# A change to a kernel

A Trainium2 kernel in raw Bass. Each change is traced through the code before it is run; then its result is given, and at the end why.

## The inputs

From the reference program:

~~~python
D_MODEL = 1024
BATCH = 1
SEQ = 256
DEPTH = 1
CHUNK = 64
Q_BLOCK = 128
SB_HEAD_DIM = 64
SB_HEADS = (D_MODEL // 2) // SB_HEAD_DIM
SB_WIDTH = SB_HEADS * SB_HEAD_DIM
GLA_HEADS = 4
GLA_DV = (D_MODEL // 2) // GLA_HEADS
GLA_DK = GLA_DV // 2
GLA_VWIDTH = GLA_HEADS * GLA_DV
GLA_KWIDTH = GLA_HEADS * GLA_DK
GLA_GATE_RANK = 16
GLA_TAU = 16.0
MIX_WIDTH = SB_WIDTH + GLA_VWIDTH
D_FF = 2816
CONV_WIDTH = 3
N_MOD = 6
EPS = 1e-6
IN_SPLITS = (SB_WIDTH, SB_WIDTH, SB_WIDTH,
             GLA_KWIDTH, GLA_KWIDTH, GLA_VWIDTH,
             GLA_VWIDTH, GLA_GATE_RANK)
IN_WIDTH = sum(IN_SPLITS)
DEPTH_2 = 2
N_A = DEPTH_2 // 2
N_B = DEPTH_2 - N_A
N_MEM = 256
HEAD_DIM = 64
RWKV_HEADS = 12
RWKV_DIM = RWKV_HEADS * HEAD_DIM
MEM_HEADS = 4
MEM_DIM = MEM_HEADS * HEAD_DIM
MIX_WIDTH_2 = RWKV_DIM + MEM_DIM
DECAY_LORA = 64
AAA_LORA = 64
MV_LORA = 32
GATE_LORA = 128
RWKV_IN = 3 * RWKV_DIM + DECAY_LORA + AAA_LORA + GATE_LORA
A_IN = RWKV_IN + MEM_DIM
MLA_HEADS = 12
def setup_inputs(seed=0):
    out = dict(first_inputs(seed))
    for name, value in second_inputs(seed + 1).items():
        if name != "x":
            out[name + "_2"] = value
    return out
def setup_inputs(seed=0):
    import zlib
    import numpy as np
    out = dict(_drawn_inputs(seed))
    spreads = {}
    factors = {'g_gla_out': 4.715,
     'g_norm2': 2.838,
     'b_conv': 5.502,
     'mem_norm_g_2': 8.0,
     'a_decay_up_2': 3.223,
     'a_lnx_g_2': 5.925,
     'a_lnx_b_2': 4.498,
     'a_norm2_g_2': 3.463,
     'kv_norm_g_2': 8.0,
     'kv_latent_g_2': 8.0,
     'b_norm1_g_2': 8.0,
     'b_q_norm_g_2': 8.0,
     'b_norm2_g_2': 4.748,
     'final_norm_g_2': 2.854}
    for name, (base, spread) in spreads.items():
        noise = np.random.default_rng([zlib.crc32(name.encode()), seed]).standard_normal(out[name].shape)
        drawn = base * np.exp(spread * noise) if base else spread * noise
        out[name] = __import__('jax').numpy.asarray(drawn.astype(out[name].dtype))
    for name, factor in factors.items():
        out[name] = (out[name] * factor).astype(out[name].dtype)
    return out
~~~

## The kernel

This version passes the check below. Parts that the changes do not touch are left out, as marked.

~~~python
import itertools
import math
from contextlib import ExitStack
import numpy as np
import concourse.bass as bass
from concourse import mybir
F = mybir.dt.float32
R = mybir.dt.float32r
I32 = mybir.dt.int32
ALU = mybir.AluOpType
ACT = mybir.ActivationFunctionType
AX = mybir.AxisListType.X
P = 128
T = 256
# ... lines 15 to 17 left out
NSPLIT = 3
# ... lines 19 to 50 left out
def constants():
# ... lines 52 to 72 left out
    half = 16
    inv = (np.float32(10000.0) ** (-np.arange(half, dtype=np.float32) / np.float32(half))).astype(np.float32)
# ... lines 75 to 112 left out
class Sig:
    def __init__(self, sem, step=1):
        self.sem, self.step, self.now, self.value, self.final = sem, step, 0, {}, False
    def tick(self, key):
        self.now += self.step
        assert self.value.setdefault(key, self.now) == self.now, key
        return self.sem, self.step
    def at(self, key):
        return self.sem, self.value[key] if self.final else self.value.get(key, 1)
# ... lines 122 to 131 left out
MUL, ADD, SUB, MAX, MIN = ALU.mult, ALU.add, ALU.subtract, ALU.max, ALU.min
def build(nc, A, outs):
    ctx = ExitStack()
    with ctx:
        sigs = []
        def sig(name, step=1):
            s = Sig(ctx.enter_context(nc.semaphore(name)), step)
            sigs.append(s)
            return s
        def sb(name, shape, dt=F, scope=ctx, side=None):
            return scope.enter_context(nc.sbuf_tensor(name, shape, dt, side=side))
        d_par, d_con0, d_con, d_x = (sig(f"landed_{n}", 16) for n in ("par", "con0", "con", "x"))
        d_mem, d_wfg = [sig(f"landed_mem{i}", 16) for i in range(4)], sig("landed_wfg", 16)
        d_mkv0 = [sig(f"landed_mkv0_{i}", 16) for i in range(4)]
        d_mkv = [sig(f"landed_mkv{i}", 16) for i in range(1, 4)]
        d_up, d_pos, d_out = (sig(f"landed_{n}", 16) for n in ("up", "pos", "out"))
        d_raw = [sig(f"landed_raw{i}", 16) for i in range(NRAW)]
        hi_made, lo_made = sig("w_hi_made"), sig("w_lo_made")
        chunk_done = sig("chunk_multiplied")
        mkv_done = sig("memory_chunk_multiplied")
        ada_done = sig("ada_chunk_scaled")
        evac_a, evac_v = sig("evacuated_by_act"), sig("evacuated_by_dve")
        h_hi_made, h_lo_made = sig("h_hi_made"), sig("h_lo_made")
        x_made = sig("x_made")
        sq_a, sq_v = sig("square_by_act"), sig("square_added_by_dve")
        rs_p, rs_a = sig("mean_by_pe"), sig("rs_by_act")
        ub_v = sig("scaled_by_dve")
        misc_pool, misc_a, misc_v = sig("const_by_pool"), sig("const_by_act"), sig("const_by_dve")
        ada_p = sig("ada_summed_by_pe")
        mod_v, mod_a = sig("mod_by_dve"), sig("mod_by_act")
        sb_p, sb_a, sb_v = sig("stick_by_pe"), sig("stick_by_act"), sig("stick_by_dve")
        gla_p, gla_a, gla_v = sig("gla_by_pe"), sig("gla_by_act"), sig("gla_by_dve")
        mem_a = sig("mem_by_act")
        up_a, up_v, m_hi_a, m_lo_v = sig("up_by_act"), sig("up_by_dve"), sig("m_hi_made"), sig("m_lo_made")
        down_p = sig("down_by_pe")
        in_a, in_v = sig("rwkv_in_by_act"), sig("rwkv_in_by_dve")
        fr_p, fr_a, fr_v = sig("front_by_pe"), sig("front_by_act"), sig("front_by_dve")
        bk_p, bk_a, bk_v = sig("back_by_pe"), sig("back_by_act"), sig("back_by_dve")
        at_p, at_a, at_v = sig("att_by_pe"), sig("att_by_act"), sig("att_by_dve")
        b_p, b_a, b_v = sig("mla_by_pe"), sig("mla_by_act"), sig("mla_by_dve")
        rope_a, rope_v = sig("rope_by_act"), sig("rope_by_dve")
        vec = sb("vec", [P, NVEC])
        con = sb("con", [P, NCON])
        raw = [sb(f"raw{i}", [P, SLOT]) for i in range(NRAW)]
        sb("pad_low", [P, 32])
        split = []
        for i, n in enumerate((0, 0, 0, 32, 32, 0)):
            if n:
                sb(f"pad_w{i}", [P, n])
            split.append(sb(f"whi{i}" if i < NSPLIT else f"wlo{i - NSPLIT}", [P, SLOT], R))
        hi_s, lo_s = split[0:NSPLIT], split[NSPLIT:2 * NSPLIT]
        X = sb("X", [P, 8, T])
# ... lines 184 to 188 left out
        h_hi = sb("h_hi", [P, 8, T], R, hx, "right")
        h_lo = sb("h_lo", [P, 8, T], R, hx, "right")
        ub = sb("ub", [P, 8, T])
        rs_t = sb("rs_t", [P, T])
        ssb = sb("ssb", [P, 3, T])
        adac = sb("adac", [P, 2, 2, P])
        masks = sb("masks", [P, 7, P], R)
# ... lines 196 to 208 left out
        bank = [two_banks[i // 2][:, 512 * (i % 2):512 * (i % 2) + 512] for i in range(8)]
# ... lines 210 to 217 left out
        def v2(b, n=2):
            return b[:, :].rearrange("p (a t) -> p a t", a=n)
# ... lines 220 to 225 left out
        def sp_chunk(sp, n):
            name, i = order[n]
            w = CHUNKS[name][1]
            if n >= NRAW:
                m = n - NRAW
                if order[m][0] == "ada":
                    sp.wait_ge(*ada_done.at(order[m][1]))
                else:
                    sp.wait_ge(*lo_made.at(split_k[order[m]]))
            sp.dma_start(raw[n % NRAW][:, 0:w], A[name][i]).then_inc(*d_raw[n % NRAW].tick(n))
# ... lines 236 to 241 left out
        def act_split(act, k):
# ... lines 243 to 249 left out
            if order[n] in ROTARY:
                for to, of in TWICE:
                    x = act.activation(by_128(hi_s[k % NSPLIT])[:, :, to], by_96(raw[n % NRAW])[:, :, of], ACT.Copy)
# ... lines 253 to 255 left out
        def dve_split(dve, k):
# ... lines 257 to 262 left out
            if order[n] in ROTARY:
                for to, of in TWICE:
                    x = dve.tensor_tensor(by_128(lo_s[s])[:, :, to], by_96(raw[n % NRAW])[:, :, of],
# ... lines 266 to 270 left out
        def pe_chunk(pe, name, i, b, xhi, xlo, nk, m=P, per=2, tok_major=False, first=None,
                     by_tile=(), run=8, beside=None):
            k = split_k[name, i]
            hi, lo = hi_s[k % NSPLIT], lo_s[k % NSPLIT]
# ... lines 275 to 277 left out
            if by_tile:
                for o, (n, kt) in enumerate(by_tile):
                    a, x = (lo if n == 1 else hi), (xlo if n == 2 else xhi)
# ... lines 281 to 284 left out
                    for j in range(n_j):
                        sp = o == len(by_tile) - 1 and j == n_j - 1
                        i_ = pe.matmul(b[0:m, j * T:(j + 1) * T], a[:, kt * step + j * m:kt * step + j * m + m],
                                       x[:, kt, :], start=o == 0 and j == 0, stop=sp)
                        if sp:
# ... lines 290 to 293 left out
            for n, (a, x) in enumerate(((hi, xhi), (lo, xhi), (hi, xlo))):
# ... lines 295 to 311 left out
                for j in range(n_j):
                    for kt in range(nk):
                        if first is not None and j == 0 and n != 1:
                            first(pe, n, kt)
                        st = n == 0 and j == 0 and kt == 0
                        sp = n == 2 and j == n_j - 1 and kt == nk - 1
# ... lines 318 to 329 left out
        def done_at(name, i):
            return chunk_done.at(split_k[name, i])
# ... lines 332 to 339 left out
        def dve_square(dve, tag, kt):
            if 1 <= kt <= 6:
# ... lines 342 to 344 left out
                dve.tensor_tensor(ssb[:, 0, :], ssb[:, 0, :], ssb[:, 1, :], ADD).then_inc(*sq_v.tick((tag, kt)))
        def x2_buffer(j):
            return ub[:, j, :]
        def act_square_x2(act, kt):
# ... lines 349 to 351 left out
            act.activation(x2_buffer(j), X[:, kt, :], ACT.Square, scale=V("g_final", kt)).then_inc(*sq_a.tick(("x2", kt)))
        def dve_square_x2(dve, kt):
            if 1 <= kt <= 6:
# ... lines 355 to 357 left out
                dve.tensor_tensor(x2_buffer(0), x2_buffer(0), x2_buffer(1), ADD).then_inc(*sq_v.tick(("x2", kt)))
# ... lines 359 to 382 left out
        def dve_scale(dve, tag, kt, src, gains, rs):
            dve.scalar_tensor_tensor(out=ub[:, kt, :], in0=src[:, kt, :], scalar=gains[:, kt:kt + 1], in1=rs,
                                     op0=MUL, op1=MUL).then_inc(*ub_v.tick((tag, kt)))
        def act_shift(act, tag, shift):
            for kt in range(8):
                act.wait_ge(*ub_v.at((tag, kt)))
# ... lines 389 to 457 left out
        def dve_ada(dve, i):
# ... lines 459 to 488 left out
            dve.tensor_tensor(z[0], z[0], z[1], ADD).then_inc(*ada_done.tick(i))
# ... lines 490 to 499 left out
        def dve_mod(dve, o, n, plus, key):
# ... lines 501 to 505 left out
            x.then_inc(*mod_v.tick(key))
# ... lines 507 to 518 left out
        def dve_square8(dve, tag):
            q = squares[tag]
            dve.wait_ge(*sq_a.at((tag, 1)))
            dve.tensor_tensor(q[:, 0:4, :], q[:, 0:4, :], q[:, 4:8, :], ADD).then_inc(*sq_v.tick((tag, 0)))
            dve.wait_ge(*sq_v.at((tag, 0)))
            dve.tensor_tensor(q[:, 0:2, :], q[:, 0:2, :], q[:, 2:4, :], ADD).then_inc(*sq_v.tick((tag, 1)))
# ... lines 525 to 536 left out
        def pe_mkv(pe, c):
            w, b = mkv_w[c], bank[c % 2]
            if c == 0:
                turns = [(j, 2 * part + kt) for part in range(4) for j in range(2) for kt in range(2)]
            else:
                pe.wait_ge(*d_mkv[c - 1].at(0))
                turns = itertools.product(range(2), range(8))
# ... lines 544 to 560 left out
        def act_evac1(act, c):
            name, i = ONE[c]
            b = bank[c % 2]
            if name == "w_in" and i >= 10:
                g = gg[:, 2 * (i - 10):2 * (i - 10) + 2, :]
                act.wait_ge(*done_one(c))
                act.activation(g, v2(b), ACT.Exp, scale=-1.0).then_inc(*evac_a.tick((name, i, "exp")))
# ... lines 568 to 570 left out
                act.activation(g, g, ACT.Exp, scale=-1.0).then_inc(*evac_a.tick((name, i, "sig")))
# ... lines 572 to 592 left out
            act.activation(to, v2(b), ACT.Copy, scale=scale).then_inc(*evac_a.tick((name, i)))
        def dve_evac1(dve, c):
# ... lines 595 to 599 left out
            if name[:3] == "mkv":
                dve.wait_ge(*rs_a.at("mem"))
                to = mkA if name == "mkv_a" else mkB
                dve.tensor_tensor(to[:, :, :], v2(b), bc(rs_m, 2, T), MUL).then_inc(*evac_v.tick((name, i)))
            elif name == "w_gf":
                dve.tensor_copy(gf, b[0:16, 0:T]).then_inc(*evac_v.tick((name, i)))
            elif i == 7:
                dve.tensor_copy(gk[:, :, :], v2(b)).then_inc(*evac_v.tick((name, i)))
            else:
                g = gg[:, 2 * (i - 10):2 * (i - 10) + 2, :]
                dve.wait_ge(*evac_a.at((name, i, "sig")))
                dve.tensor_tensor(g, v2(b), g, MUL).then_inc(*evac_v.tick((name, i)))
# ... lines 612 to 656 left out
        def dve_z(dve, p):
            s = p % NW
            dve.wait_ge(*sb_a.at(("ln", p)))
            dve.scalar_tensor_tensor(out=sW[s][:, :, :], in0=zpair(p), scalar=0.0, in1=sW[s][:, :, :], op0=MAX,
                                     op1=ADD).then_inc(*sb_v.tick(("max", p)))
# ... lines 662 to 694 left out
        def dve_gate(dve):
            dve.wait_ge(*gla_p.at("gate"))
            for j in range(2):
                dve.tensor_scalar(g1[:, j, :], GA[:, j * T:j * T + T], V("b_fg2", j), None,
                                  ADD).then_inc(*gla_v.tick(("bias", j)))
# ... lines 700 to 709 left out
        def dve_scan(dve):
# ... lines 711 to 715 left out
            dve.tensor_tensor_scan(g2f, rmask[:, 0:512], g1f, 0.0, MUL, ADD).then_inc(*gla_v.tick("cum"))
# ... lines 717 to 751 left out
        def dve_kv(dve, p):
# ... lines 753 to 755 left out
            for c in range(4):
                src = (GA, GB)[c % 2][:, (c // 2) * 256:(c // 2) * 256 + 256]
                if c == 0:
                    dve.tensor_copy(S1[:, p, 0, :], src).then_inc(*gla_v.tick(("S", p, 0)))
                else:
                    dve.wait_ge(*gla_v.at(("S", p, c - 1)))
                    dve.scalar_tensor_tensor(out=S1[:, p, c, :], in0=S1[:, p, c - 1, :],
                                             scalar=gdec[:, p * 4 + c:p * 4 + c + 1], in1=src, op0=MUL,
                                             op1=ADD).then_inc(*gla_v.tick(("S", p, c)))
# ... lines 765 to 775 left out
        def dve_go(dve, par):
            dve.wait_ge(*gla_a.at(("sq", par)))
            dve.tensor_copy(og[:, par:4:2, :], v2((GA, GB)[par])).then_inc(*gla_v.tick(("og", par)))
        gsq = [g2, g1]
        def act_gsq(act, par):
            act.wait_ge(*gla_p.at("o"))
            act.activation(gsq[par][:, :, :], v2((GA, GB)[par]), ACT.Square).then_inc(*gla_a.tick(("sq", par)))
# ... lines 783 to 787 left out
        def act_grs(act, par):
            g = gsq[par][:, :, :]
            act.wait_ge(*gla_p.at(("sq", par)))
            act.activation(g, v2((GA, GB)[par]), ACT.Ln, bias=C("eps"), scale=1.0 / 128).then_inc(*gla_a.tick(("ln", par)))
# ... lines 792 to 828 left out
        def act_one(act):
# ... lines 830 to 845 left out
            act.wait_ge(*ub_v.at(("n1", 4)))
# ... lines 847 to 893 left out
        def dve_one(dve):
# ... lines 895 to 903 left out
            for kt in range(0, 8, 4):
                dve.tensor_tensor(ub[:, kt:kt + 4, :], X[:, kt:kt + 4, :], bc(rs_t[:, :], 4, T),
                                  MUL).then_inc(*ub_v.tick(("n1", kt)))
# ... lines 907 to 918 left out
            for kt in range(8):
# ... lines 920 to 922 left out
                dve.tensor_scalar(ub[:, kt, :], ub[:, kt, :], mod[:, 8 + kt:9 + kt], mod[:, kt:kt + 1], MUL,
                                  ADD).then_inc(*ub_v.tick(("h1", kt)))
                dve.wait_ge(*ub_v.at(("h1", kt)))
# ... lines 926 to 1051 left out
        GATE1, GATE2 = mod[:, 16:24], mod[:, 40:48]
# ... lines 1053 to 1065 left out
        def act_residual(act, name, then=None):
            for i in range(4):
                if i == 0 and name == "w_out":
                    act.wait_ge(*ada_p.at(17))
                if i == 3 and then is not None:
                    act.wait_ge(*done_at(name, 3))
                    for kt in range(8):
                        act_gain1(act, then[0], kt, X, then[1], x_made.at((name, kt)))
                for f in (2 * i, 2 * i + 1):
                    act.wait_ge(*x_made.at((name, f)))
                    act_square(act, name, f, X[:, f, :])
                if i < 3 or then is not None:
                    act_split(act, split_k[name, i] + 3)
        def act_residual_a(act):
            def squares(*fs):
                for f in fs:
                    act.wait_ge(*x_made.at(("a_out", f)))
                    act_square(act, "a_out", f, X[:, f, :])
# ... lines 1084 to 1087 left out
            act.wait_ge(*done_at("a_out", 3))
            for kt in range(8):
                act_gain1(act, "nf2", kt, X, V("a_g2", 0, 8), x_made.at(("a_out", kt)))
            squares(4, 5, 6, 7)
            act_split(act, split_k["a_out", 3] + 3)
        def dve_residual_a(dve):
            def tiles(i):
                dve.wait_ge(*done_at("a_out", i))
                for j in range(2):
                    f = 2 * i + j
                    dve.tensor_tensor(X[:, f, :], res_bank("a_out", i)[:, j * T:j * T + T], X[:, f, :],
                                      ADD).then_inc(*x_made.tick(("a_out", f)))
# ... lines 1100 to 1108 left out
            for kt in range(8):
                dve_gain1(dve, "nf2", kt, X, V("a_g2", 0, 8))
# ... lines 1111 to 1113 left out
        def dve_residual(dve, name, then=None):
            for i in range(4):
                dve.wait_ge(*done_at(name, i))
                for j in range(2):
                    f = 2 * i + j
                    src = res_bank(name, i)[:, j * T:j * T + T]
                    if name == "w_out":
                        dve.scalar_tensor_tensor(out=X[:, f, :], in0=src, scalar=GATE1[:, f:f + 1], in1=X[:, f, :],
                                                 op0=MUL, op1=ADD).then_inc(*x_made.tick((name, f)))
                    else:
                        dve.tensor_tensor(X[:, f, :], src, X[:, f, :], ADD).then_inc(*x_made.tick((name, f)))
                if i == 3 and then is not None:
                    for kt in range(8):
                        dve_gain1(dve, then[0], kt, X, then[1])
# ... lines 1128 to 1130 left out
                    dve_square(dve, name, f)
                if name == "w_out" and i == 3:
                    dve_split(dve, split_k[name, 2] + 3)
                    return
                if name != "w_out" or i != 2:
                    dve_split(dve, split_k[name, i] + 3)
                else:
                    dve.wait_ge(*ada_p.at(19))
                    dve_mod(dve, 32, 8, True, "scale2")
                    dve_mod(dve, 24, 8, False, "shift2")
                    dve.wait_ge(*mod_v.at("scale2"))
                    dve.tensor_tensor(mod[:, 32:40], mod[:, 32:40], V("g_norm2", 0, 8), MUL).then_inc(*mod_v.tick("gain2"))
                    dve.wait_ge(*mod_v.at("gain2"))
        wait_bank = {"w_out": lambda pe, i: (wait_evac1(pe, N1 - 4 + i) if i > 1 else pe.wait_ge(*sb_a.at(("w", 2))))}
# ... lines 1145 to 1152 stand in the diff
        DOWN = {"w_up": "w_down", "a_gu": "a_down", "b_gu": "b_down"}
        BEFORE = {"w_up": "w_out", "a_gu": "a_out", "b_gu": "b_out"}
        GAIN = {"a_gu": "a_g2", "b_gu": "b_g2"}
        def pe_ffn(pe, tag, up):
            before = BEFORE[up]
            if up == "w_up":
                pe_spin(pe, bank[5], 3)
                pe_mean(pe, before, bank[4])
                pe_spin(pe, bank[5], 4)
            for i in range(22):
                b = bank[i % 4]
                if i < 4:
                    r = RBANK.get(before, (0, 1, 2, 3)).index(i)
                    pe.wait_ge(*x_made.at((before, 2 * r + 1)))
                elif up == "w_up":
# ... lines 1168 to 1172 left out
                if up == "w_up" and i % 4 == 2 and 2 < i <= 18:
                    pe_ada(pe, 19 + i // 4)
                if i == 0 and up != "w_up":
                    pe_mean(pe, before, bank[4])
            down = DOWN[up]
            for f in range(8):
                b = bank[4 + f % 4]
                if f >= 4:
                    pe.wait_ge(*x_made.at(("down" + tag, f - 4)))
                elif f == 0:
                    pe.wait_ge(*rs_a.at(before))
                elif f == 3 and up == "w_up":
                    pe.wait_ge(*mod_v.at("gate2"))
                for half in range(2):
# ... lines 1187 to 1207 stand in the diff
            before = BEFORE[up]
            if up == "w_up":
                act_rs(act, before, bank[4])
                act_shift(act, "n" + tag, mod[:, 24:32])
                act_split(act, split_k["w_out", 3] + 3)
            for i in range(24):
                if i < 22:
                    b, z = bank[i % 4], u[i % NU]
                    if up == "w_up":
                        act.wait_ge(*done_at(up, i))
                        if i >= NU:
                            act.wait_ge(*m_lo_v.at((tag, i - NU)))
                        for j in range(2):
                            f = i + 22 * j
# ... lines 1222 to 1233 left out
                if i >= 2:
# ... lines 1235 to 1237 left out
                    act.activation(m_hi[:, i - 2, :], u[(i - 2) % NU][:, 0, :], ACT.Copy).then_inc(*m_hi_a.tick((tag, i - 2)))
            down = DOWN[up]
            for f in range(8):
                for half in range(2):
                    act_split(act, split_k[down, 2 * f + half] + 3)
                if then is not None:
                    if f == 0:
                        act.wait_ge(*done_at(up, 21))
                        if tag == "f1":
                            act.wait_ge(*misc_v.at("g12"))
                    act_gain1(act, then[0], f, X, then[1], x_made.at(("down" + tag, f)))
                act.wait_ge(*x_made.at(("down" + tag, f)))
                act_square(act, "down" + tag, f, X[:, f, :])
                if tag == "f1":
                    act_square_x2(act, f)
        def dve_ffn(dve, tag, up, then=None):
            before = BEFORE[up]
            if up == "w_up":
                dve.wait_ge(*rs_a.at(before))
                for kt in range(8):
                    dve_scale(dve, "n" + tag, kt, X, mod[:, 32:40], rs_t[:, :])
                dve_shift(dve, "n" + tag, mod[:, 24:32])
                dve_split(dve, split_k["w_out", 3] + 3)
            for i in range(24):
                if i < 22:
                    b, z = bank[i % 4], u[i % NU]
                    if up == "w_up":
                        for j in (1, 0):
                            f = i + 22 * j
                            dve.wait_ge(*up_a.at((tag, "tap2", i, j)))
                            dve.scalar_tensor_tensor(out=z[:, j, 1:T], in0=b[:, j * T:j * T + T - 1],
                                                     scalar=V("w_conv1", f), in1=z[:, j, 1:T], op0=MUL,
                                                     op1=ADD).then_inc(*up_v.tick((tag, "tap1", i, j)))
                        for j in (1, 0):
                            f = i + 22 * j
                            dve.wait_ge(*up_v.at((tag, "tap1", i, j)))
                            x = dve.scalar_tensor_tensor(out=z[:, j, 2:T], in0=b[:, j * T:j * T + T - 2],
                                                         scalar=V("w_conv0", f), in1=z[:, j, 2:T], op0=MUL, op1=ADD)
                        x.then_inc(*up_v.tick((tag, "tap0", i)))
                    else:
                        dve.wait_ge(*done_at(up, i))
                        if i == 0:
                            dve.wait_ge(*rs_a.at(before))
                        dve.tensor_tensor(z[:, 1, :], b[:, 0:T], rs_t[:, :], MUL).then_inc(*up_v.tick((tag, "rs", i)))
# ... lines 1282 to 1286 left out
                        dve.tensor_tensor(g12[:, :], V("g_final", 0, 8), V("a_g1", 0, 8), MUL).then_inc(*misc_v.tick("g12"))
                        dve_mod(dve, 40, 8, True, "gate2")
                        dve.wait_ge(*mod_v.at("gate2"))
                        dve.wait_ge(*misc_v.at("g12"))
                if 1 <= i < 23:
                    z, b = u[(i - 1) % NU], bank[(i - 1) % 4]
                    dve.wait_ge(*up_a.at((tag, "silu", i - 1)))
                    other = z[:, 0, :] if up == "w_up" else b[:, T:2 * T]
                    dve.tensor_tensor(z[:, 0, :], other, z[:, 1, :], MUL).then_inc(*up_v.tick((tag, "mul", i - 1)))
                if i >= 2:
                    dve.wait_ge(*m_hi_a.at((tag, i - 2)))
                    dve.tensor_tensor(m_lo[:, i - 2, :], u[(i - 2) % NU][:, 0, :], m_hi[:, i - 2, :].bitcast(F),
                                      SUB).then_inc(*m_lo_v.tick((tag, i - 2)))
            down = DOWN[up]
            for f in range(8):
                b = bank[4 + f % 4]
                dve_split(dve, split_k[down, 2 * f] + 3)
# ... lines 1304 to 1313 stand in the diff
                    dve_gain1(dve, then[0], f, X, then[1])
                dve_split(dve, split_k[down, 2 * f + 1] + 3)
                if then is not None and f < 7:
                    dve_gain1(dve, then[0], f, X, then[1])
                dve_square(dve, "down" + tag, f)
                if tag == "f1":
                    dve_square_x2(dve, f)
        class Head:
            def __init__(self, key, S, cp, st, rows):
                self.key, self.S, self.cp, self.rows, self.n = key, S, cp, rows, rows[1].stop
                self.mx, self.sums, self.inv = st[:, 0:2], st[:, 2:4], st[:, 4:6]
        ALL_KEYS, CAUSAL = (slice(0, 256), slice(256, 512)), (slice(0, 128), slice(128, 384))
        def qk_mem(q, mk, h):
            r0 = 64 * (h % 2)
            return q[r0:r0 + 64, h // 2, :], mk[r0:r0 + 64, h // 2, :]
        def pe_scores_mem(pe, hd, q, k):
            a, b = hd.rows
            pe.matmul(hd.S[:, a], q[:, 0:P], k, start=True, stop=False)
            pe.matmul(hd.S[:, b], q[:, P:T], k, start=False, stop=True).then_inc(*at_p.tick((hd.key, "s")))
        def dve_maxima(dve, hd):
            dve.wait_ge(*at_p.at((hd.key, "s")))
            for j, w in enumerate(hd.rows):
                x = dve.reduce_max(hd.mx[:, j:j + 1], hd.S[:, w], AX, negate=True)
            x.then_inc(*at_v.tick((hd.key, "max")))
        def act_weights(act, hd, before=None):
            act.wait_ge(*at_v.at((hd.key, "max")))
            if before is not None:
                act.wait_ge(*at_p.at((before.key, "o")))
# ... lines 1342 to 1344 left out
            x.then_inc(*at_a.tick((hd.key, "p")))
        def dve_normed(dve, hd):
            dve.wait_ge(*at_a.at((hd.key, "p")))
            dve.reciprocal(hd.inv, hd.sums).then_inc(*at_v.tick((hd.key, "inv")))
            dve.wait_ge(*at_v.at((hd.key, "inv")))
            for j, w in enumerate(hd.rows):
                x = dve.tensor_scalar(hd.cp[:, w], hd.cp[:, w], hd.inv[:, j:j + 1], None, MUL)
            x.then_inc(*at_v.tick((hd.key, "norm")))
        def pe_turn_q(pe, hd):
            pe.wait_ge(*at_v.at((hd.key, "norm")))
# ... lines 1355 to 1362 left out
            x.then_inc(*at_p.tick((hd.key, "t")))
        def act_turned(act, hd):
            act.wait_ge(*at_p.at((hd.key, "t")))
            act.activation(hd.cp[:, 0:hd.n], hd.S[:, 0:hd.n], ACT.Copy).then_inc(*at_a.tick((hd.key, "t")))
        def pe_weighted(pe, hd, o, v):
            rest = o if hd.rows is ALL_KEYS else o[:, P:T]
            pe.matmul(o, v[:, 0, :], hd.cp[:, 0:T], start=True, stop=False)
            pe.matmul(rest, v[:, 1, :], hd.cp[:, T:hd.n], start=False, stop=True).then_inc(*at_p.tick((hd.key, "o")))
# ... lines 1371 to 1429 left out
        def sp_up(sp):
            sp.wait_ge(*x_made.at(("downf1", 7)))
            sp.dma_start(upda[:, :], A["up_da"]).then_inc(*d_up.tick("da"))
            sp.dma_start(upg[:, :], A["up_g"]).then_inc(*d_up.tick("g"))
# ... lines 1434 to 1437 left out
        def dve_ain(dve, n):
            i = A_IN[n]
            b = ABANK[n]
            dve.wait_ge(*done_at("a_in", n))
            if i == 10:
                dve.scalar_tensor_tensor(out=qm[:, :, :], in0=v2(b), scalar=0.125, in1=bc(rs_t[:, :], 2, T), op0=MUL,
# ... lines 1444 to 1447 left out
            dve.tensor_tensor(ssb[:, 0:2, :], v2(b), bc(rs_t[:, :], 2, T), MUL).then_inc(*in_v.tick(("z", n)))
# ... lines 1449 to 1456 left out
        def act_lora(act):
# ... lines 1458 to 1460 left out
            act.activation(lo2[:, 1, :], lo2[:, 1, :], ACT.Sigmoid).then_inc(*in_a.tick("sig"))
        def dve_shift_token(dve, n):
# ... lines 1463 to 1465 left out
            for j in range(2):
# ... lines 1467 to 1469 left out
                dve.scalar_tensor_tensor(out=o[:, 1:T], in0=ssb[:, j, 0:T - 1], scalar=V("mu", f), in1=o[:, 1:T],
                                         op0=MUL, op1=ADD).then_inc(*in_v.tick(("p", i, j)))
# ... lines 1472 to 1481 left out
        def pe_front(pe, q, s):
            at, rt, b, k, v, t, sg, cu = front_of(q)
            if s == "up":
                pe.wait_ge(*in_a.at("sig"))
# ... lines 1486 to 1507 left out
        def act_front(act, q, s):
# ... lines 1509 to 1548 left out
            if s == "norm":
                act.wait_ge(*fr_p.at((q, "sq")))
                act.activation(t, v2(FA), ACT.Ln, bias=C("tiny")).then_inc(*fr_a.tick((q, "ln")))
# ... lines 1552 to 1625 left out
        def pe_back(pe, q, s):
# ... lines 1627 to 1630 left out
            X, E, XV, Re = blocks(at), blocks(k), blocks(b), k
# ... lines 1632 to 1774 left out
        def act_back(act, q, s):
# ... lines 1776 to 1798 left out
            if s == "N1":
                act.wait_ge(*bk_p.at((q, s)))
                act.activation(b, v2(A[:, 0:512]), ACT.Ln, bias=C("lnx_eps"), scale=1.0 / 64).then_inc(*bk_a.tick((q, "ln")))
                act.wait_ge(*bk_a.at((q, "ln")))
                act.activation(b, b, ACT.Exp, scale=-0.5).then_inc(*bk_a.tick((q, s)))
        def dve_back(dve, q, s):
# ... lines 1805 to 1807 left out
            X = blocks(at)
# ... lines 1809 to 1815 left out
            if s == "D":
                dve.wait_ge(*bk_v.at((q, "lv1")))
                dve.tensor_tensor(D, D, bc(C("id64"), 8, CH), ADD).then_inc(*bk_v.tick((q, s)))
# ... lines 1819 to 1825 left out
            if s[0] == "a":
                dve.wait_ge(*bk_p.at((q, s)))
                dve.tensor_tensor(eight(X), halves_of(A), mask8(LEVELS[int(s[1])]), MUL).then_inc(*bk_v.tick((q, s)))
            if s[0] == "b":
                dve.wait_ge(*bk_p.at((q, s)))
                dve.tensor_tensor(in_turn(D), halves_of(B), in_turn(D), ADD).then_inc(*bk_v.tick((q, s)))
# ... lines 1832 to 1834 left out
            if s == "X3":
                dve.wait_ge(*bk_p.at((q, s)))
                dve.tensor_tensor(by_parity(k), halves_of(A), by_parity(rt), ADD).then_inc(*bk_v.tick((q, s)))
            if s == "X4":
# ... lines 1839 to 1845 left out
                dve.tensor_tensor(QT.rearrange("p (c j) f -> p c j f", j=2),
                                  two[:, :, 256:384].rearrange("p c (j f) -> p c j f", f=CH),
                                  C("id64").rearrange("p (c j f) -> p c j f", c=1, j=1).to_broadcast([P, 2, 2, CH]),
                                  ADD).then_inc(*bk_v.tick((q, s)))
# ... lines 1850 to 1857 left out
            if s == "N0":
                dve.wait_ge(*bk_p.at((q, s)))
                dve.scalar_tensor_tensor(out=rt, in0=v2(B[:, 0:512]), scalar=-1.0 / 64, in1=rt, op0=MUL,
                                         op1=ADD).then_inc(*bk_v.tick((q, s)))
            if s == "N1":
# ... lines 1863 to 1866 left out
                for j in range(2):
                    n = 2 * q + j
                    dve.scalar_tensor_tensor(out=rt[:, j, :], in0=rt[:, j, :], scalar=V("lnx_g", n), in1=t[:, j, :],
                                             op0=MUL, op1=ADD).then_inc(*bk_v.tick((q, "bonus", j)))
                dve.wait_ge(*bk_v.at((q, "bonus", 1)))
                dve.wait_ge(*bk_p.at((q, "gate")))
                dve.tensor_tensor(rt, rt, v2(B[:, 512:1024]), MUL).then_inc(*bk_v.tick((q, "N2")))
        def pe_mem(pe, h, phase):
            hd = headsA[h]
            if phase == "scores":
                if h < 2:
                    pe.wait_ge(*in_v.at(("z", 0)))
                else:
                    pe.wait_ge(*at_a.at((headsA[h - 2].key, "t")))
# ... lines 1881 to 1883 left out
            else:
                pe.wait_ge(*at_a.at((hd.key, "t")))
# ... lines 1886 to 1893 left out
        def act_mem_pair(act, z):
            act.wait_ge(*at_p.at((headsA[2 * z + 1].key, "o")))
# ... lines 1896 to 2185 left out
        def dve_a(dve):
# ... lines 2187 to 2194 left out
            def root():
                dve.wait_ge(*rs_a.at("x2"))
                dve.tensor_tensor(rs_t[:, :], rs1, rs2, MUL).then_inc(*in_v.tick("rs"))
# ... lines 2198 to 2219 left out
            dve.tensor_scalar(oma[:, :], V("k_a", 0, 6), -1.0, 1.0, MUL, ADD).then_inc(*misc_v.tick("oma"))
# ... lines 2221 to 2363 left out
        turns = sb("turns", [P, T], F, sc)
# ... lines 2365 to 2380 left out
        def sp_pos(sp):
            sp.wait_ge(*x_made.at(("downf2", 7)))
            sp.dma_start(posi[:, :], A["pos"].partition_broadcast(P)).then_inc(*d_pos.tick(0))
# ... lines 2384 to 2386 left out
        def pe_scores(pe, s):
            hd = headsB[s]
            if s >= 3:
                pe.wait_ge(*at_a.at((headsB[s - 3].key, "t")))
# ... lines 2391 to 2401 left out
            pe.matmul(hd.S[:, 0:384], M_ID, M_IL, start=False, stop=True).then_inc(*at_p.tick((hd.key, "s")))
        def pe_values(pe, s):
            hd = headsB[s]
            pe.wait_ge(*at_a.at((hd.key, "t")))
# ... lines 2406 to 2412 left out
        def act_mix_b(act, n):
            f = tile_b(n)
            act.wait_ge(*at_p.at((("B", 2 * n + 1), "o")))
            act.wait_ge(*done_at("kv_down", 1))
# ... lines 2417 to 2422 left out
        def dve_angle(dve):
# ... lines 2424 to 2428 left out
            dve.tensor_scalar(turns[:, :], posf[:, :], C("per"), C("turn"), MUL, ADD).then_inc(*rope_v.tick("turns"))
            dve.wait_ge(*rope_v.at("turns"))
            dve.tensor_scalar(turns[:, :], turns[:, :], MAGIC, None, ADD).then_inc(*rope_v.tick("up"))
            dve.wait_ge(*rope_v.at("up"))
            dve.tensor_scalar(turns[:, :], turns[:, :], MAGIC, None, SUB).then_inc(*rope_v.tick("whole"))
        def dve_reduced(dve):
            dve.wait_ge(*rope_v.at("whole"))
            for n, part in enumerate((PI_A, PI_B, PI_C)):
                dve.scalar_tensor_tensor(out=posf[:, :], in0=turns[:, :], scalar=-part, in1=posf[:, :], op0=MUL,
                                         op1=ADD).then_inc(*rope_v.tick(("less", n)))
                dve.wait_ge(*rope_v.at(("less", n)))
            dve.tensor_scalar(posf[:, :], posf[:, :], C("phase"), None, ADD).then_inc(*rope_v.tick("phase"))
# ... lines 2441 to 2446 left out
        def dve_table(dve):
            dve.wait_ge(*rope_a.at("sin"))
            dve.tensor_scalar(qtab[ROPE, :], ktab[ROPE, :], QK_SCALE, None, MUL)
            dve.tensor_scalar(qtab[0:64, :], ktab[0:64, :], 0.0, QK_SCALE, MUL, ADD).then_inc(*rope_v.tick("table"))
# ... lines 2451 to 2478 left out
        def dve_scaled(dve, tag):
            n, o, _ = LAT[tag]
            dve.wait_ge(*rs_a.at(tag))
            for j in range(n):
                dve.scalar_tensor_tensor(out=ub[:, o + j, :], in0=ct[:, j, :],
                                         scalar=V("lat_g" if tag == "lat" else "qn_g", j), in1=rs_l[:, :], op0=MUL,
                                         op1=MUL).then_inc(*ub_v.tick((tag, j)))
        def act_part(act, tag):
            n, o, _ = LAT[tag]
            for j in range(n):
                act.wait_ge(*ub_v.at((tag, j)))
                act.activation(c_hi[:, o + j, :], ub[:, o + j, :], ACT.Copy).then_inc(*b_a.tick((tag, "hi", j)))
        def dve_part(dve, tag):
            n, o, _ = LAT[tag]
            for j in range(n):
                dve.wait_ge(*b_a.at((tag, "hi", j)))
                dve.tensor_tensor(c_lo[:, o + j, :], ub[:, o + j, :], c_hi[:, o + j, :].bitcast(F),
                                  SUB).then_inc(*b_v.tick((tag, "lo", j)))
        def wait_c(tag):
            def first(pe, n, kt):
                if n == 0:
                    pe.wait_ge(*b_a.at((tag, "hi", kt)))
                else:
                    pe.wait_ge(*b_v.at((tag, "lo", kt)))
            return first
        def act_bevac(act, c):
            name, i = BCH[c]
            b = BBANK[c]
            act.wait_ge(*done_at(name, i))
# ... lines 2508 to 2512 left out
        def dve_bevac(dve, c):
            name, i = BCH[c]
            b = BBANK[c]
            dve.wait_ge(*done_at(name, i))
            if c < 5:
                dve.wait_ge(*rs_a.at("downf2"))
            if c == 0:
                dve.tensor_tensor(ct[:, 0:2, :], v2(b), bc(rs_t[:, :], 2, T), MUL).then_inc(*b_v.tick(("evac", c)))
            elif c == 1:
                dve.tensor_tensor(kr[ROPE, :], b[ROPE, 0:T], rs_t[ROPE, :], MUL).then_inc(*b_v.tick(("evac", c)))
# ... lines 2523 to 2528 left out
            elif name == "b_in":
                dve.tensor_tensor(ct[:, 2 * i - 2:2 * i, :], v2(b), bc(rs_t[:, :], 2, T), MUL).then_inc(*b_v.tick(("evac", c)))
            else:
                dve.wait_ge(*rope_v.at("table"))
                dve.tensor_tensor(qc[:, 2 * i:2 * i + 2, :], v2(b), bc(qtab[:, :], 2, T), MUL).then_inc(*b_v.tick(("evac", c)))
# ... lines 2534 to 2653 left out
        def act_b(act):
            def gain():
                act.wait_ge(*done_at("a_down", 15))
# ... lines 2657 to 2876 left out
        def sp_mkv(sp, c):
            name, i = ONE[c]
            sp.dma_start(mkv_w[c], A[name][i]).then_inc(*d_mkv[c - 1].tick(0))
        def sp_program(sp):
            sp.dma_start(vec[:, :], A["vecs"]).then_inc(*d_par.tick(0))
            for n in range(len(order)):
                if n == 0:
                    for h in range(4):
                        t2, c2 = slice(2 * h, 2 * h + 2), slice(512 * h, 512 * h + 512)
                        sp.dma_start(mem[:, t2, :], A["memT"][:, t2, :]).then_inc(*d_mem[h].tick(0))
                        sp.dma_start(mkv_w[0][:, c2], A["mkv_a"][0][:, c2]).then_inc(*d_mkv0[h].tick(0))
                if n == 2:
                    sp.dma_start(con[:, 0:NFIRST], A["cons"][:, 0:NFIRST]).then_inc(*d_con0.tick(0))
                    sp_mkv(sp, 1)
                    sp.dma_start(X[:, :, :], A["xT"]).then_inc(*d_x.tick(0))
# ... lines 2892 to 2895 left out
                if order[n] == WHEN_CON:
                    sp.dma_start(con[:, NFIRST:NCON], A["cons"][:, NFIRST:NCON]).then_inc(*d_con.tick(0))
                    sp.dma_start(wfg[:, :], A["w_fg2"]).then_inc(*d_wfg.tick(0))
# ... lines 2899 to 2903 left out
            for j in range(4):
                sp.wait_ge(*x_made.at(("out", 2 * j + 1)))
                sp.dma_start(outs[:, 2 * j:2 * j + 2, :], X[:, 2 * j:2 * j + 2, :]).then_inc(*d_out.tick(j))
            sp.wait_ge(*d_out.at(3))
# ... lines 2908 to 3031 left out
~~~

## The check

Each version is built for the chip and then run in the instruction-level simulator with its race detector on. The run must end, and the outputs must be finite and agree with the reference within bounds. A version can fail by a data race, a semaphore race, a deadlock, NaN or inf, wrong values, a read of memory that it has not written, or a refusal by the build. The simulator fills memory that was never written with NaN and refuses most reads of bytes that still belong to an earlier tile. The race detector takes semaphore waits and drains, with what follows from them, as order. Queue order serves between TensorE's matmuls and transposes, except in the row-tile case below; on another engine it does not order a compute instruction's write after an earlier compute instruction's read, whatever the distance. It also counts as data races, when nothing orders them, two engines on one PSUM bank and 32-partition quadrant, reads included; two matmuls from different row tiles of one tiling mode into one bank and quadrant; and two Pool instructions in which different Q7 cores both read or both write the same 16 partitions, the cores being counted from each operand's start partition. A wait on an engine's compute instruction covers its earlier compute instructions. Most reads of SBUF or PSUM bytes last written under another tensor's name are refused, padding included.

## Change 1, to the kernel above

~~~diff
--- before.py
+++ after.py
@@ -1145,8 +1145,8 @@
         mix_of = {"w_out": (mm_hi, mm_lo)}
         sc.close()
         s2 = ExitStack()
-        m_hi = sb("m_hi", [P, 22, T], R, s2)
-        m_lo = sb("m_lo", [P, 22, T], R, s2)
+        gated = sb("gated", [P, 2, 22, T], R, s2)
+        m_hi, m_lo = gated[:, 0, :, :], gated[:, 1, :, :]
         NU = 4
         u = [sb(f"u{i}", [P, 2, T], F, s2) for i in range(NU)]
         s2.close()
@@ -1187,21 +1187,26 @@
                     k = split_k[down, 2 * f + half]
                     hi, lo = hi_s[k % NSPLIT], lo_s[k % NSPLIT]
                     pe.wait_ge(*hi_made.at(k))
-                    if f == 0 and half == 1:
-                        turns = [(n, kt) for kt in range(11) for n in range(3)]
+                    if f == 0:
+                        turns = [(n, kt) for kt in range(11) for n in range(2)]
+                    elif f < 7:
+                        turns = [(n, kt) for kt in range(11) for n in range(2)]
                     else:
                         turns = [(n, kt) for n in range(3) for kt in range(11)]
                     for o, (n, kt) in enumerate(turns):
-                        a, x = (lo if n == 1 else hi), (m_lo if n == 2 else m_hi)
+                        g = 11 * half + kt
+                        w = (lo if n == 1 else hi)[:, kt * P:kt * P + P]
                         if n == 1:
                             pe.wait_ge(*lo_made.at(k))
                         if f == 0 and n == 0:
-                            pe.wait_ge(*m_hi_a.at((tag, 11 * half + kt)))
-                        if f == 0 and n == 2:
-                            pe.wait_ge(*m_lo_v.at((tag, 11 * half + kt)))
+                            pe.wait_ge(*m_hi_a.at((tag, g)))
+                            pe.wait_ge(*m_lo_v.at((tag, g)))
                         last = o == len(turns) - 1
-                        x_ = pe.matmul(b[:, 0:T], a[:, kt * P:kt * P + P], x[:, 11 * half + kt, :],
-                                       start=half == 0 and o == 0, stop=half == 1 and last)
+                        st, sp = half == 0 and o == 0, half == 1 and last
+                        if f < 7 and n == 0:
+                            x_ = pe.matmul(v2(b), w, gated[:, :, g, :], start=st, stop=False)
+                        else:
+                            x_ = pe.matmul(b[:, 0:T], w, (m_lo if n == 2 else m_hi)[:, g, :], start=st, stop=sp)
                         if last:
                             x_.then_inc(*chunk_done.tick(k))
         def act_ffn(act, tag, up, then=None):
@@ -1304,10 +1309,21 @@
                 dve.wait_ge(*done_at(down, 2 * f + 1))
                 key = ("down" + tag, f)
                 if up == "w_up":
+                    if f < 7:
+                        dve.scalar_tensor_tensor(out=X[:, f, :], in0=b[:, T:2 * T], scalar=GATE2[:, f:f + 1],
+                                                 in1=X[:, f, :], op0=MUL, op1=ADD).then_inc(*ub_v.tick(key))
+                        dve.wait_ge(*ub_v.at(key))
                     dve.scalar_tensor_tensor(out=X[:, f, :], in0=b[:, 0:T], scalar=GATE2[:, f:f + 1], in1=X[:, f, :],
                                              op0=MUL, op1=ADD).then_inc(*x_made.tick(key))
                 else:
-                    dve.tensor_tensor(ub[:, f, :], b[:, 0:T], rs_t[:, :], MUL).then_inc(*ub_v.tick(key))
+                    of = b[:, 0:T]
+                    if f < 7:
+                        of = ub[:, f, :]
+                        dve.tensor_copy(of, b[:, T:2 * T]).then_inc(*ub_v.tick((key, "low")))
+                        dve.wait_ge(*ub_v.at((key, "low")))
+                        dve.tensor_tensor(of, b[:, 0:T], of, ADD).then_inc(*ub_v.tick((key, "sum")))
+                        dve.wait_ge(*ub_v.at((key, "sum")))
+                    dve.tensor_tensor(ub[:, f, :], of, rs_t[:, :], MUL).then_inc(*ub_v.tick(key))
                     dve.wait_ge(*ub_v.at(key))
                     dve.tensor_tensor(X[:, f, :], ub[:, f, :], X[:, f, :], ADD).then_inc(*x_made.tick(key))
                 if then is not None and f == 7:
~~~

### Trace

1. The hunks in order.
- Allocation: `m_hi` and `m_lo`, two tensors [P, 22, T] of R, become `gated` [P, 2, 22, T] of R in `s2`, and the two names become views of it.
- `pe_ffn`, down part: for f 0..6 the turns become (n, kt) with n in 0..1, and n == 0 multiplies 512 columns, `gated[:, :, g, :]`, into `v2(b)` of banks 4..7. For f 7 the three passes on `b[:, 0:T]` remain. The f == 0 waits on `m_hi_a` and `m_lo_v` now stand together.
- `dve_ffn`, w_up: for f < 7 an extra `scalar_tensor_tensor` on `b[:, T:2 * T]` into `X[:, f, :]`, ticking `ub_v`.
- `dve_ffn`, otherwise: for f < 7 a copy of the high half into `ub[:, f, :]`, an add of the low half, and then the old multiply and add; two new `ub_v` keys.

2. Allocation. Before: 2 × 22 × 256 × 4 = 45056 bytes per partition. After: the same 45056. The second half starts 22528 bytes in, a multiple of 32, so `u0` to `u3` need no more space. The writers are `act.activation(m_hi[:, i - 2, :], ...)` and `dve.tensor_tensor(m_lo[:, i - 2, :], ...)`, which now write under the name `gated`. The new read `gated[:, :, g, :]` uses the same name. `m_hi[:, i - 2, :].bitcast(F)` is still a slice that is then bitcast. The dtype stays R for both halves.

3. Legality of the wide matmul. Moving operand: partition dim 128, then [5632, 2], [1, 256], so 512 columns, which is the moving limit. Output: `v2(b)` is [P, 2, 256] in fp32, 2048 bytes, and `bank[i]` is a slice of 512 columns starting at a multiple of 512 within `two_banks`, so exactly one bank. The Trainium skill's PSUM page allows one bank per matmul. Weights: `w` is [P, 128] at kt * 128, the same slice as the old `a`. Both dims of the moving operand after dim 0 stay within a partition.

4. Do the products come out right? For f = 0, half 0: o = 0 is (0, 0), g = 0, `start=True`, with hi × [m_hi | m_lo] overwriting all 512 columns. o = 1 is (1, 0): lo × m_hi is added on `b[:, 0:T]`, start False. o = 2 is (0, 1), g = 1, added on both halves. Half 1, o = 0: g = 11, `st` False, added. Last: o = 21, (1, 10), g = 21, on the low half with `sp` True. The low half is hi·m_hi + lo·m_hi, and the high half is hi·m_lo. Their sum is the old three-term sum. A middle trip, f = 5, uses bank[5] and works identically. For f = 7, `f < 7` is false, turns are the three passes, and n == 2 takes `m_lo[:, g, :]`.

5. Do the accumulate bits hold? The PSUM page says that a start clears the bits of the whole bank over the quadrants written. The only start per f is the first matmul, which also writes all the columns that the same f adds to (all 512 for f < 7), so each of them has its bit set before the next turn adds. The narrow n == 1 matmul has start False and clears nothing.

6. Could the high half be refused because its last matmul carries `stop=False`? By the PSUM page `last_mm` has no observable effect. In `pe_chunk`, by_tile path, `sp = o == len(by_tile) - 1 and j == n_j - 1` likewise leaves the j = 0 columns without a stop whenever `n_j` is 2, and `dve_residual` and others read both halves. That shape is already read within one bank, so a stop per column is not required.

7. Does something live in the high half of banks 4..7 that the old narrow writes spared? Bank 4: the mean is written by `pe_mean(pe, before, bank[4])`, and f == 0 waits `rs_a.at(before)`, the ScalarE result that reads it. Bank 5: `pe_spin` writes it from the same TensorE queue, before the up loop. Bank 7: `elif f == 3 and up == "w_up": pe.wait_ge(*mod_v.at("gate2"))` guards it; after `gate2` the gates are in `mod`, and the down loop reads `GATE2 = mod[:, 40:48]`. The location of the `pe_ada` results is in lines left out. The wait at f == 3 fits bank 7, and even in another of these banks the old start and the bank × quadrant rule already required the same order. For the residual banks, the up loop's i = 0..3 waits `x_made.at((before, 2 * r + 1))` for every residual chunk, ahead of the down part.

8. Bank reuse inside the down loop. f = 4 writes bank 4 again after `x_made.at(("down" + tag, 0))`. In the w_up arm the high half is read by the first instruction, DVE waits `ub_v.at(key)`, and the second reads the low half and ticks `x_made`. In the other arm the copy and the sum are both waited for before the multiply and the final add that ticks `x_made`. All bank reads are therefore covered by the tick. DVE starts only after `done_at(down, 2 * f + 1)`, whose increment sits on the last matmul; matmuls complete in program order by the TensorE page, so the earlier wide ones have landed. The same wait keeps PE and DVE out of one bank at a time.

9. Waits of f == 0. Old half 0 waited for `m_hi_a` 0..10, then `lo_made`. Now kt = 0 waits `m_hi_a` and `m_lo_v` of g = 0, then `lo_made.at(k)`. Could the earlier `lo_made` or `m_lo_v` close a cycle? Between those waits and the end of the chunk PE makes no increment: `if last: x_.then_inc(*chunk_done.tick(k))` is the only one. The set of waits in half 0 previously included n == 2, so it held `m_lo_v` 0..10 as well. Reordering waits with no increment among them cannot create a cycle. The last pair, g = 21, comes from i = 23 of the ACT and DVE loops, ahead of their down loops. For f ≥ 1 all 22 pairs have been waited for by PE at f = 0.

10. DVE w_up arm: hazards on X. The first instruction reads and writes `X[:, f, :]`. The second reads it after `dve.wait_ge(*ub_v.at(key))`, so both the read-after-write and the write-after-write are ordered. Other engines' earlier reads of `X[:, f, :]` stood against a DVE write right after the same `done_at` wait; no wait was removed there. ACT reads X only after `x_made.at(("down" + tag, f))`, ticked by the second instruction, so the half-finished X is not observed. Value: gate × high + gate × low + X, correct. Each instruction has one PSUM input.

11. DVE other arm: hazards on `ub`. The copy writes `ub[:, f, :]`, the `(key, "low")` wait follows, the sum reads and rewrites it, the `(key, "sum")` wait follows, the multiply rewrites it, the `key` wait follows, and X reads it. The sum takes one PSUM input and one SBUF input. The multiply takes two SBUF inputs starting at partition 0, so no quadrant mismatch arises. For f = 7 `of` is `b[:, 0:T]`, the old line.

12. Does the earlier write of `ub[:, f, :]` meet the x2 sums of tag f1? `x2_buffer(j)` is `ub[:, j, :]`, with DVE adding buffer 1 into 0; the choice of j is in a line left out. In the other arm DVE uses ub 0 at f = 0, but ACT squares into x2 storage only for tag f1, which takes the w_up arm. At f = 1 DVE's scratch in the other arm is ub 1. At f = 2..6 the scratch in the other arm is ub 2..6. The bytes are the ones the old multiply wrote, and between the `done_at` wait and that old write no other wait stood, so nothing that protected it has been bypassed.

13. Semaphore keys. `ub_v` is ticked by DVE throughout in the printed lines. The w_up key ("down" + tag, f) was not ticked in `ub_v` before in this loop, and the "low" and "sum" keys are nested tuples distinct from it, so `setdefault` sees one value each. Every later value is renumbered through `at`, and DVE waits right after each new tick.

14. Weighing. The space is identical, the products and bits are complete, and every new bank read precedes the `x_made` tick that releases its bank. The riskiest new access is the full-bank write into the high half of banks 4..7, closed by `rs_a.at(before)`, `mod_v.at("gate2")` and `x_made.at(("down" + tag, f - 4))`. What stays unseen is where `pe_ada` keeps its sums and the body of `x2_buffer`'s callers; neither shows a fault. The forecast is that the version passes.

Verdict before the run: it passes the check (chance of passing: 88 in 100).

### Result

The version passed the check. It also gave the right result on a Trainium2 chip.

## Why change 1 passed

A near version failed with a data race:

~~~text
PsumBankConflict: PSUM bank conflict (core 0): DVE READ(banks3) and the earlier PE WRITE(banks3) both use PSUM bank 7, partitions 0-31, and nothing orders them: the earlier instruction is PE instruction #2464 and engine DVE is only synchronized with PE instructions through #2453.
Prior Instruction I-7716 :  PE Matmult wait:S[w_lo_made]>=55 out=[dt.float32@banks3_set+512:[[1024, 128], [1, 256]]] in=[dt.float32r@gated_set+5376:[[11264, 128], [1, 256]], dt.float32r@wlo0_set+1280:[[2048, 128], [1, 128]]] start_tensor_calc=False stop_tensor_calc=True tile_size=(128, 128) tile_position=(0, 0)  update:S[chunk_multiplied]++1
[cut]
~~~

From that version to this one (the hunks that bear on the fault; one other is left out):

~~~diff
--- before.py
+++ after.py
@@ -1190,10 +1190,11 @@
                     if f == 0:
                         turns = [(n, kt) for kt in range(11) for n in range(2)]
+                    elif f < 7:
+                        turns = [(n, kt) for kt in range(11) for n in range(2)]
                     else:
-                        turns = [(n, kt) for kt in range(11) for n in range(2)]
-                        if f == 7 and half == 1:
-                            turns = [(n, kt) for n in range(2) for kt in range(11)]
+                        turns = [(n, kt) for n in range(3) for kt in range(11)]
                     for o, (n, kt) in enumerate(turns):
                         g = 11 * half + kt
+                        w = (lo if n == 1 else hi)[:, kt * P:kt * P + P]
                         if n == 1:
                             pe.wait_ge(*lo_made.at(k))
@@ -1202,12 +1203,9 @@
                             pe.wait_ge(*m_lo_v.at((tag, g)))
                         last = o == len(turns) - 1
-                        if n == 0:
-                            x_ = pe.matmul(v2(b), hi[:, kt * P:kt * P + P], gated[:, :, g, :],
-                                           start=half == 0 and o == 0, stop=False)
-                            if f == 7 and half == 1 and kt == 10:
-                                x_.then_inc(*down_p.tick(tag))
+                        st, sp = half == 0 and o == 0, half == 1 and last
+                        if f < 7 and n == 0:
+                            x_ = pe.matmul(v2(b), w, gated[:, :, g, :], start=st, stop=False)
                         else:
-                            x_ = pe.matmul(b[:, 0:T], lo[:, kt * P:kt * P + P], m_hi[:, g, :],
-                                           start=False, stop=half == 1 and last)
+                            x_ = pe.matmul(b[:, 0:T], w, (m_lo if n == 2 else m_hi)[:, g, :], start=st, stop=sp)
                         if last:
                             x_.then_inc(*chunk_done.tick(k))
@@ -1309,25 +1307,22 @@
                 b = bank[4 + f % 4]
                 dve_split(dve, split_k[down, 2 * f] + 3)
+                dve.wait_ge(*done_at(down, 2 * f + 1))
                 key = ("down" + tag, f)
-                if f == 7:
-                    dve.wait_ge(*down_p.at(tag))
-                else:
-                    dve.wait_ge(*done_at(down, 2 * f + 1))
                 if up == "w_up":
-                    dve.scalar_tensor_tensor(out=X[:, f, :], in0=b[:, T:2 * T], scalar=GATE2[:, f:f + 1], in1=X[:, f, :],
-                                             op0=MUL, op1=ADD).then_inc(*ub_v.tick(key))
-                    dve.wait_ge(*ub_v.at(key))
-                    if f == 7:
-                        dve.wait_ge(*done_at(down, 15))
+                    if f < 7:
+                        dve.scalar_tensor_tensor(out=X[:, f, :], in0=b[:, T:2 * T], scalar=GATE2[:, f:f + 1],
+                                                 in1=X[:, f, :], op0=MUL, op1=ADD).then_inc(*ub_v.tick(key))
+                        dve.wait_ge(*ub_v.at(key))
                     dve.scalar_tensor_tensor(out=X[:, f, :], in0=b[:, 0:T], scalar=GATE2[:, f:f + 1], in1=X[:, f, :],
                                              op0=MUL, op1=ADD).then_inc(*x_made.tick(key))
                 else:
-                    dve.tensor_tensor(ub[:, f, :], b[:, T:2 * T], rs_t[:, :], MUL).then_inc(*ub_v.tick((key, "low")))
-                    dve.wait_ge(*ub_v.at((key, "low")))
-                    dve.tensor_tensor(X[:, f, :], ub[:, f, :], X[:, f, :], ADD).then_inc(*ub_v.tick((key, "added")))
-                    dve.wait_ge(*ub_v.at((key, "added")))
-                    if f == 7:
-                        dve.wait_ge(*done_at(down, 15))
-                    dve.tensor_tensor(ub[:, f, :], b[:, 0:T], rs_t[:, :], MUL).then_inc(*ub_v.tick(key))
+                    of = b[:, 0:T]
+                    if f < 7:
+                        of = ub[:, f, :]
+                        dve.tensor_copy(of, b[:, T:2 * T]).then_inc(*ub_v.tick((key, "low")))
+                        dve.wait_ge(*ub_v.at((key, "low")))
+                        dve.tensor_tensor(of, b[:, 0:T], of, ADD).then_inc(*ub_v.tick((key, "sum")))
+                        dve.wait_ge(*ub_v.at((key, "sum")))
+                    dve.tensor_tensor(ub[:, f, :], of, rs_t[:, :], MUL).then_inc(*ub_v.tick(key))
                     dve.wait_ge(*ub_v.at(key))
                     dve.tensor_tensor(X[:, f, :], ub[:, f, :], X[:, f, :], ADD).then_inc(*x_made.tick(key))
~~~

The place most easily broken is the bank read by DVE while PE still accumulates in it. The two sums sit in two halves of one bank, so the high half being complete does not make it readable. Here `dve.wait_ge(*done_at(down, 2 * f + 1))` stands before every read of `b`. Its increment is on the last matmul of half 1, which is a narrow one for every f and comes after every wide one.

The near version replaced that wait at f == 7 with `dve.wait_ge(*down_p.at(tag))`, ticked by the wide matmul at kt == 10, with the narrow pass reordered behind it. The message fits: PE #2464 writes `banks3_set+512`, 256 columns, from `gated_set+5376` (21 × 256, g = 21) and `wlo0_set+1280` (kt = 10). DVE is synchronized through #2453, and 2464 − 2453 = 11 is the narrow pass. The message does not print the DVE instruction; likely it is the read of `b[:, T:2 * T]`. The deciding rule, per bank and 32-partition quadrant and regardless of columns, comes from the message and the Trainium skill's PSUM page, which reports `PSUM_COLLISION` on silicon. The near version was not run on a chip, as far as shown.

The passing version also gives f == 7 the three narrow passes, so no high half is left to add. Values hold because each f gives its bank one start, on its first matmul, covering all columns that the same f later adds to.

The trace in hindsight. The forecast was right. Step 8 decided it: it ties the DVE reads to `done_at(down, 2 * f + 1)` and says this keeps PE and DVE out of one bank. Steps 4 and 5 settle the sums and the bits. Step 7 rested on left-out lines for where `pe_ada` puts its sums, and step 12 on the left-out choice of `j` for the squares; the pass settles both doubts for the checker. Step 6 supported the missing stop partly by an existing pattern, besides the PSUM page's statement on `last_mm`; the run confirms it.

To carry over. When one PSUM bank is split into two column halves that hold separate sums, check that a reader on another engine waits for the last matmul into either half, because the conflict goes by bank and 32-partition quadrant.
